# A change to a kernel

A Trainium2 kernel in Tile for eight cores. Each change is traced through the code before it is run; then its result is given, and at the end why.

## The inputs

From the reference program:

~~~python
D_MODEL = 2048
BATCH = 1
SEQ = 256
DEPTH = 1
CHUNK = 64
D_MIX = D_MODEL
D_ATTN = D_MIX // 2
D_POOL = D_MIX - D_ATTN
HEAD_DIM = 128
N_HEADS = D_ATTN // HEAD_DIM
POOL_WINDOWS = (2, 4, 8, 16)
N_POOL_GROUPS = len(POOL_WINDOWS)
POOL_GROUP_DIM = D_POOL // N_POOL_GROUPS
D_FF = ((8 * D_MODEL // 3 + 127) // 128) * 128
Q_BLOCK = 128
N_MOD = 9
D_IN_PROJ = 3 * D_ATTN + N_HEADS + D_POOL
EPS = 1e-6
kernel_name = "hybrid_fox_pool_macaron_block"
_drawn_inputs = setup_float32
def setup_float32(seed: int = 0) -> dict:
    key = jax.random.key(0)
    ks = jax.random.split(key, 20)
    L = DEPTH
    return {
        "x": _nrm(ks[0], (BATCH, SEQ, D_MODEL), 1.0),
        "c": _nrm(ks[1], (BATCH, D_MODEL), 1.0),
        "w_ada": _nrm(ks[2], (L, D_MODEL, N_MOD * D_MODEL), 0.5 * D_MODEL ** -0.5),
        "b_ada": _nrm(ks[3], (L, N_MOD * D_MODEL), 0.02),
        "ffn1_norm_g": 1.0 + _nrm(ks[4], (L, D_MODEL), 0.05),
        "ffn1_w_in": _nrm(ks[5], (L, D_MODEL, 2 * D_FF), D_MODEL ** -0.5),
        "ffn1_w_out": _nrm(ks[6], (L, D_FF, D_MODEL), D_FF ** -0.5),
        "mix_norm_g": 1.0 + _nrm(ks[7], (L, D_MODEL), 0.05),
        "w_in": _nrm(ks[8], (L, D_MODEL, D_IN_PROJ), D_MODEL ** -0.5),
        "b_forget": jax.random.uniform(ks[9], (L, N_HEADS), jnp.float32, 1.0, 4.0),
        "q_norm_g": 1.0 + _nrm(ks[10], (L, HEAD_DIM), 0.05),
        "k_norm_g": 1.0 + _nrm(ks[11], (L, HEAD_DIM), 0.05),
        "pool_w": _nrm(ks[12], (L, N_POOL_GROUPS, POOL_GROUP_DIM, POOL_GROUP_DIM), POOL_GROUP_DIM ** -0.5),
        "pool_scale": 1.0 + _nrm(ks[13], (L, D_POOL), 0.1),
        "w_out": _nrm(ks[14], (L, D_MIX, D_MODEL), D_MIX ** -0.5),
        "ffn2_norm_g": 1.0 + _nrm(ks[15], (L, D_MODEL), 0.05),
        "ffn2_w_in": _nrm(ks[16], (L, D_MODEL, 2 * D_FF), D_MODEL ** -0.5),
        "ffn2_w_out": _nrm(ks[17], (L, D_FF, D_MODEL), D_FF ** -0.5),
        "final_norm_g": 1.0 + _nrm(ks[18], (D_MODEL,), 0.05),
    }
def setup_float32(seed=0):
    import zlib
    import numpy as np
    out = dict(_drawn_inputs(seed))
    spreads = {}
    factors = {'b_ada': 2.884,
     'ffn1_norm_g': 7.48,
     'mix_norm_g': 5.109,
     'q_norm_g': 8.0,
     'k_norm_g': 8.0,
     'pool_scale': 2.864,
     'ffn2_norm_g': 7.303}
    for name, (base, spread) in spreads.items():
        noise = np.random.default_rng([zlib.crc32(name.encode()), seed]).standard_normal(out[name].shape)
        drawn = base * np.exp(spread * noise) if base else spread * noise
        out[name] = __import__('jax').numpy.asarray(drawn.astype(out[name].dtype))
    for name, factor in factors.items():
        out[name] = (out[name] * factor).astype(out[name].dtype)
    return out
def setup_inputs():
    return {k: jnp.asarray(v).astype(jnp.bfloat16) for k, v in setup_float32(0).items()}
~~~

## The kernel

This version passes the check below.

~~~python
import concourse.bass as bass
from concourse import mybir
BF = mybir.dt.bfloat16
F32 = mybir.dt.float32
I32 = mybir.dt.int32
AF = mybir.ActivationFunctionType
ALU = mybir.AluOpType
AX = mybir.AxisListType
GROUPS = [list(range(8))]
FF = 688
EPS = 1e-6
NEG = -1.0e30
KT = [(0, 115), (115, 115), (230, 115), (345, 115), (460, 114), (574, 114)]
CB = [(0, 256), (256, 256), (512, 176)]
AG_GROUPS = [[0, 1], [2], [3, 4], [5], [6, 7], [8]]
def input_shard_spec():
    a = ("core_a", "core_b", "hbm")
    return {
        "c": (None, a),
        "w_ada": (None, a, None),
        "ffn1_w_out": (None, a, None),
        "ffn2_w_out": (None, a, None),
        "b_forget": (None, a),
    }
def kernel(tc, ins, outs):
    nc = tc.nc
    out = outs[0]
    V, A, T, P = nc.vector, nc.scalar, nc.tensor, nc.gpsimd
    pid = nc.sync.partition_id()
    grp = pid // 2
    vgrp = nc.vector.partition_id() // 2
    def mm(o, l, r, start, stop):
        return T.matmul(o, l, r, start=start, stop=stop)
    with tc.sbuf_pool(name="const", bufs=1) as cp, tc.sbuf_pool(
        name="wts", bufs=1
    ) as wp, tc.sbuf_pool(name="act", bufs=1) as ap_, tc.psum_pool(
        name="ps", bufs=1
    ) as pp:
        def bank(i, shape=(128, 512), dt=F32, name="bk"):
            return pp.tile(list(shape), dt, name=f"{name}{i}", tag=f"b{i}", bufs=1)
        gall = cp.tile([36, 9, 512], BF, name="gall")
        gath = [gall[:, g[0] : g[-1] + 1, :] for g in AG_GROUPS]
        rs = [cp.tile([128, 2048], BF, name=f"rs{h}") for h in range(2)]
        hz = [cp.tile([128, 128, 16], BF, name=f"hz{h}") for h in range(2)]
        ofull = [hz[h][:].rearrange("p t k -> p (t k)").rearrange("p (r f) -> p r f", r=8) for h in range(2)]
        shared = [gall[:]] + [t[:] for t in rs + hz]
        coll = tc.collective(replica_groups=GROUPS, shared_outs=shared, sems=26)
        cc = coll.__enter__()
        nsem = [0]
        def send(dst, src, acquire=None, **pat):
            sem = cc.sems[nsem[0]]
            nsem[0] += 1
            inc = cc.remote_dma_broadcast_einops(dst, src, remote_sem=sem, **pat)
            cc.wait_inc(sem, inc, acquire=[acquire if acquire is not None else dst])
        man = tc.manual_schedule()
        man.__enter__()
        wdmas = []
        small = []
        def sync_after(d, inst, why):
            tc.add_manual_dep(
                d.ins,
                inst.ins.name,
                mybir.DependencyInfo(mybir.DependencyClass.Sync, mybir.DependencyReason.DATA),
                reason=why,
            )
        def wdma(o, i, rate=330.0, hold=None):
            d = nc.sync.dma_start(out=o, in_=i)
            n = 2
            for v in o.shape:
                n *= v
            ahead, j = 0.0, len(wdmas) - 1
            while j >= 0 and ahead < 2.4:
                ahead += wdmas[j][1]
                j -= 1
            if j >= 0:
                sync_after(d, wdmas[j][0], "queue depth")
            if hold is not None:
                sync_after(d, hold, "an exchange goes first")
            wdmas.append((d, n / rate / 1e3))
            if small and (len(wdmas) < 8 or len(wdmas) > 30):
                nc.sync.dma_start(**small.pop(0))
            return d
        xin, zns = [], []
        def load_x(h):
            t = wp.tile([128, 2048], BF, name=f"x{h}", tag="wo", bufs=6)
            zns.append(wp.tile([128, 2048], BF, name=f"zn{h}", tag="wo", bufs=6))
            for q in range(1 + h):
                n = 2048 // (1 + h)
                nc.sync.dma_start(
                    out=t[:, q * n : q * n + n],
                    in_=ins["x"][0, h * 128 : h * 128 + 128, q * n : q * n + n],
                )
            xin.append(t)
        ada_src = ins["w_ada"][0].rearrange("(k p) n -> p k n", p=128)
        ada_w = {}
        def load_ada(c, hold=None):
            t = wp.tile([128, 2, 2048], BF, name="ada", bufs=3)
            for q in range(4):
                wdma(
                    t[:, :, q * 512 : q * 512 + 512],
                    ada_src[:, :, c * 2048 + q * 512 : c * 2048 + q * 512 + 512],
                    hold=None if q else hold,
                )
            ada_w[c] = t
        def load_win(name, hold=None):
            src = ins[name][0].rearrange("(k p) (two n) -> p k two n", p=128, two=2)
            ts = []
            for k in range(16):
                t = wp.tile([128, 2, FF], BF, name="win", bufs=16)
                for a in range(2):
                    wdma(t[:, a, :], src[:, k, a, bass.ds(pid * FF, FF)], hold=hold if k == 1 and a == 0 else None)
                ts.append(t)
            return ts
        def load_wo(name, hold=None):
            src = ins[name][0]
            ts = [wp.tile([128, 2048], BF, name="wo", bufs=6) for _ in KT]
            def part(i, q, hold=None):
                o, n = KT[i]
                wdma(ts[i][0:n, q * 1024 : q * 1024 + 1024], src[o : o + n, q * 1024 : q * 1024 + 1024], hold=hold)
            if hold is None:
                for i in range(6):
                    part(i, 0)
                    part(i, 1)
                return ts
            for i in range(6):
                part(i, 0, None if i else hold)
            return ts, lambda hold: [part(i, 1, None if i else hold) for i in range(6)]
        cv = cp.tile([2, 128], BF, name="cv")
        A.dma_start(out=cv[:], in_=ins["c"][0, :].rearrange("(k p) -> k p", p=128))
        load_x(0)
        vecs = cp.tile([51, 128], BF, name="vecs")
        for i, n in enumerate(["ffn1_norm_g", "mix_norm_g", "ffn2_norm_g"]):
            small.append(dict(out=vecs[i * 16 : i * 16 + 16, :], in_=ins[n][0, :].rearrange("(k p) -> k p", p=128)))
        bsrc = ins["b_ada"][0, :].rearrange("(c a f) -> a c f", c=9, a=4)
        small.append(dict(out=gall[32:36, :, :], in_=bsrc[:, :, :]))
        small.append(dict(out=vecs[48:49, :], in_=ins["q_norm_g"][0:1, :]))
        small.append(dict(out=vecs[49:50, :], in_=ins["k_norm_g"][0:1, :]))
        small.append(dict(out=vecs[50:51, :], in_=ins["pool_scale"][0:1, bass.ds(pid * 128, 128)]))
        load_ada(0)
        load_ada(1)
        load_x(1)
        xo = ap_.tile([128, 2048], BF, name="y", bufs=2)
        small.append(
            dict(
                out=xo[0:32, :],
                in_=ins["x"][0].rearrange("(h r) d -> h r d", h=2)[:, bass.ds(pid * 16, 16), :],
            )
        )
        bfg = cp.tile([128, 1], BF, name="bfg")
        small.append(dict(out=bfg[:], in_=ins["b_forget"][0:1, 0:1].to_broadcast([128, 1])))
        gfin = cp.tile([128, 256], BF, name="gfin")
        vi = cp.tile([128, 128], F32, name="vi")
        P.iota(vi[:], [[1, 128]], base=0, channel_multiplier=-1, allow_small_or_imprecise_dtypes=True)
        ri = cp.tile([36, 1], I32, name="ri")
        P.iota(ri[:], [[0, 1]], base=0, channel_multiplier=1)
        fi = cp.tile([128, 128], F32, name="fi")
        P.iota(fi[:], [[1, 128]], base=1, channel_multiplier=0, allow_small_or_imprecise_dtypes=True)
        vm = cp.tile([128, 128], I32, name="vm")
        P.iota(vm[:], [[1, 128]], base=128, channel_multiplier=-1)
        bi = cp.tile([128, 128], F32, name="bi")
        P.iota(bi[:], [[1, 8], [0, 16]], base=0, channel_multiplier=0, allow_small_or_imprecise_dtypes=True)
        ident = cp.tile([128, 128], BF, name="ident")
        V.tensor_scalar(ident[:], vi[:], 0.0, None, op0=ALU.is_equal)
        rif = cp.tile([36, 1], F32, name="rif")
        V.tensor_scalar(ri[:], ri[:], 3, None, op0=ALU.bitwise_and)
        V.tensor_copy(rif[:], ri[:])
        sel4 = cp.tile([36, 4], BF, name="sel4")
        V.tensor_scalar(sel4[:], fi[0:36, 0:4], -1.0, rif[:, 0:1], op0=ALU.add, op1=ALU.is_equal)
        epsb = cp.tile([128, 1], F32, name="epsb")
        V.memset(epsb[:], EPS)
        def rsqrt_steps(dst, src, n, scale, E=V):
            w = ap_.tile([128, 2, n], F32, name=f"rsq{n}", bufs=4)
            m, t, y = w[:, 0, :], w[:, 1, :], dst
            E.tensor_scalar(m, src, -0.5 * scale, -0.5 * EPS, op0=ALU.mult, op1=ALU.add)
            yield
            E.tensor_scalar(
                y.bitcast(I32), m.bitcast(I32), -0.5, 519526879.0, op0=ALU.mult, op1=ALU.add
            )
            yield
            for _ in range(2):
                E.tensor_mul(t, y, y)
                yield
                E.tensor_mul(t, t, m)
                yield
                if E is V:
                    E.scalar_tensor_tensor(y, t, 1.5, y, op0=ALU.add, op1=ALU.mult)
                else:
                    E.tensor_scalar(t, t, 1.5, None, op0=ALU.add)
                    E.tensor_mul(y, y, t)
                yield
        def run(*steps):
            steps = list(steps)
            while steps:
                steps = [g for g in steps if next(g, g) is not g]
        def rsqrt(*a):
            run(rsqrt_steps(*a))
        zT = [None, None]
        ssx = cp.tile([128, 2, 4], F32, name="ssx")
        def prep_x(h):
            ss = ssx[:, h, :]
            zn, x = zns[h], xin[h]
            if h:
                A.activation(zn[:], x[:], AF.Square, accum_out=ss[:, 2:3])
                rsqrt(ss[:, 3:4], ss[:, 2:3], 1, 1.0 / 2048, P)
                return
            A.activation(zn[:, 0:1024], x[:, 0:1024], AF.Square, accum_out=ss[:, 0:1])
            V.scalar_tensor_tensor(
                zn[:, 1024:2048], x[:, 1024:2048], 1.0, x[:, 1024:2048],
                op0=ALU.mult, op1=ALU.mult, accum_out=ss[:, 1:2],
            )
            V.tensor_add(ss[:, 2:3], ss[:, 0:1], ss[:, 1:2])
            rsqrt(ss[:, 3:4], ss[:, 2:3], 1, 1.0 / 2048)
            scale_x(0)
        def scale_x(h):
            for g in range(2):
                c = slice(g * 1024, g * 1024 + 1024)
                V.tensor_scalar(zns[h][:, c], xin[h][:, c], ssx[:, h, 3:4], None, op0=ALU.mult)
        wz = cp.tile([128, 512], BF, name="wz")
        V.memset(wz[:], 0.5)
        def warm(n, b):
            pw = bank(b, name="warm")
            for _ in range(n):
                mm(pw[:], ident[:], wz[:], True, True)
        def prep_T(h, banks):
            ts = [bank(b, (128, 8, 128), BF, "zT") for b in banks]
            for k in range(16):
                T.transpose(ts[k % 2][:, k // 2, :], zns[h][:, k * 128 : k * 128 + 128], ident[:])
            zT[h] = ts
        pc = bank(5, (128, 2), BF, "pc")
        T.transpose(pc[:], cv[:], ident[0:2, 0:2])
        cact = cp.tile([128, 2], F32, name="cact")
        A.activation(cact[:], pc[:], AF.Silu)
        cb = cp.tile([128, 2, 32], BF, name="cb")
        A.activation(cb[:], cact[:].unsqueeze(2).to_broadcast([128, 2, 32]), AF.Copy)
        warm(8, 2)
        prep_x(0)
        prep_T(0, (6, 7))
        parts = {}
        chunk_of = {c: (i, j) for i, g in enumerate(AG_GROUPS) for j, c in enumerate(g)}
        def ada_mm(c, b, later=False):
            i, j = chunk_of[c]
            if j == 0:
                parts[i] = cp.tile([128, 2, 512], BF, name="part", bufs=2)
            pa = bank(b, name="pa")
            for k in range(2):
                for a in range(4):
                    last = T.matmul(
                        pa[32 * a : 32 * a + 32, :],
                        cb[:, k, :],
                        ada_w[c][:, k, a * 512 : a * 512 + 512],
                        start=k == 0,
                        stop=k == 1,
                        tile_position=(0, 32 * a),
                    )
            def finish(eng=A):
                if eng is A:
                    A.activation(parts[i][:, j, :], pa[:], AF.Copy)
                else:
                    V.tensor_copy(parts[i][:, j, :], pa[:])
                if j == len(AG_GROUPS[i]) - 1:
                    send(
                        gath[i][0:32, :, :].rearrange("p c f -> p (c f)"),
                        parts[i][0:128:32, 0 : j + 1, :].rearrange("p c f -> p (c f)"),
                        acquire=gath[i][0:32, :, :],
                        repeat="R a f -> S (R a) f",
                    )
            if later:
                return finish
            finish(V if c == 0 else A)
            return last
        ada_mm(0, 0)
        warm(3, 2)
        last = ada_mm(1, 1)
        win1 = load_win("ffn1_w_in", hold=last)
        pv = bank(5, (128, 51), BF, "pv")
        T.transpose(pv[:], vecs[:], ident[0:51, 0:51])
        gcol = cp.tile([128, 51], F32, name="gcol")
        V.tensor_copy(gcol[:], pv[:])
        prep_x(1)
        modc = cp.tile([128, 9, 16], F32, name="modc")
        def mods(i, b):
            g = AG_GROUPS[i]
            pm = bank(b, (128, 3, 16), F32, "pm")
            for j, c in enumerate(g):
                for q in range(4):
                    mm(pm[:, j, q:16:4], gath[i][:, j, q * 128 : q * 128 + 128], sel4[:], True, True)
            for j, c in enumerate(g):
                if c % 3 == 0:
                    V.tensor_copy(modc[:, c, :], pm[:, j, :])
                elif c % 3 == 1:
                    s = c // 3
                    V.scalar_tensor_tensor(
                        modc[:, c, :], pm[:, j, :], 1.0, gcol[:, s * 16 : s * 16 + 16],
                        op0=ALU.add, op1=ALU.mult,
                    )
                else:
                    V.tensor_scalar(modc[:, c, :], pm[:, j, :], 1.0 if c == 5 else 0.5, None, op0=ALU.mult)
        selA = cp.tile([36, 4, 128], BF, name="selA")
        V.tensor_copy(selA[:], sel4[:].unsqueeze(2).to_broadcast([36, 4, 128]))
        grow = cp.tile([128, 2048], F32, name="grow")
        def gate_row(i, a, b, factor):
            pg = bank(b, name="pg")
            mm(pg[:], selA[:, a, :], gath[i][:, 0, :], True, True)
            A.activation(grow[:, a * 512 : a * 512 + 512], pg[:], AF.Copy, scale=factor)
        warm(8, 0)
        mods(0, 2)
        h1 = [hz[h][:].rearrange("p t k -> p (t k)").rearrange("p (k t) -> p k t", k=16) for h in range(2)]
        def modulate(h):
            for k in range(16):
                src = zT[h][k % 2][:, k // 2, :]
                if k % 2 == 0:
                    V.tensor_scalar(
                        h1[h][:, k, :], src, modc[:, 1, k : k + 1], modc[:, 0, k : k + 1],
                        op0=ALU.mult, op1=ALU.add,
                    )
                else:
                    A.activation(
                        h1[h][:, k, :], src, AF.Identity,
                        scale=modc[:, 1, k : k + 1], bias=modc[:, 0, k : k + 1],
                    )
        modulate(0)
        scale_x(1)
        wo1 = load_wo("ffn1_w_out")
        load_ada(2)
        x32 = cp.tile([128, 2, 16, 16], F32, name="x32")
        def own_x(b):
            px = bank(b, (128, 16, 32), BF, "px")
            for k in range(16):
                T.transpose(px[:, k, :], xo[0:32, k * 128 : k * 128 + 128], ident[0:32, 0:32])
            V.tensor_copy(x32[:], px[:].rearrange("p k (h t) -> p h t k", h=2))
        def ffn_in(pw, lhs, w, k):
            for (o, n), p in zip(CB, pw):
                mm(p[:, 0 : 2 * n], lhs(k), w[k][:, :, o : o + n], k == 0, k == 15)
        def ffn_act(pw):
            a = ap_.tile([128, FF], BF, name="actv", bufs=2)
            for (o, n), p in zip(CB, pw):
                s = ap_.tile([128, 256], F32, name="silu", bufs=2)
                A.activation(s[:, 0:n], p[:, 0:n], AF.Silu)
                V.tensor_mul(a[:, o : o + n], s[:, 0:n], p[:, n : 2 * n])
            return a
        def ffn_T1(a, b):
            pt = bank(b, (128, 3, 128), BF, "pt")
            aT = ap_.tile([128, 6, 128], BF, name="actT", bufs=2)
            for i in range(3):
                o, n = KT[i]
                T.transpose(pt[0:n, i, :], a[:, o : o + n], ident[:])
            A.activation(aT[0:115, 0:3, :], pt[0:115], AF.Copy)
            return aT
        def ffn_T2(a, aT, b):
            pt = bank(b, (128, 3, 128), BF, "pt")
            for i in range(3, 6):
                o, n = KT[i]
                T.transpose(pt[0:n, i - 3, :], a[:, o : o + n], ident[:])
            V.tensor_copy(aT[0:114, 4:6, :], pt[0:114, 1:3, :])
            V.tensor_copy(aT[0:115, 3, :], pt[0:115, 0, :])
        def evac(y, j, p, gated=False):
            c = slice(j * 512, j * 512 + 512)
            if gated:
                V.tensor_mul(y[:, c], p, grow[:, c])
            elif j % 2:
                V.tensor_copy(y[:, c], p)
            else:
                A.activation(y[:, c], p, AF.Copy)
        def y_tile():
            return ap_.tile([128, 2048], BF, name="y", bufs=2)
        def rs_send(h, y, i):
            c = slice(i * 1024, i * 1024 + 1024)
            send(rs[h][:, c], y[:, c], rearrange="R (S t) f -> S (R t) f", sizes={"t": 16})
        sel16 = cp.tile([128, 16], BF, name="sel16")
        ones = cp.tile([128, 128], F32, name="ones")
        identf = cp.tile([128, 128], F32, name="identf")
        def view(bk):
            return bk[:, 0:256].rearrange("p (t k) -> p t k", k=16)
        def chain1(h, s, bk):
            t = ap_.tile([128, 16, 16], F32, name="t3", bufs=1)
            q = ap_.tile([128, 16, 16], F32, name="sq", bufs=2)
            r = ap_.tile([128, 16], F32, name="red", bufs=2)
            ps = view(bk)
            for k in range(16):
                mm(ps[:, :, k], rs[h][:, k * 128 : k * 128 + 128], sel16[:], True, True)
            V.tensor_mul(t[:], ps, modc[:, 3 * s + 2, :].unsqueeze(1).to_broadcast([128, 16, 16]))
            V.tensor_add(x32[:, h], x32[:, h], t[:])
            V.tensor_mul(q[:], x32[:, h], x32[:, h])
            V.tensor_reduce(r[:], q[:], axis=AX.X, op=ALU.add)
            return r
        bc = lambda c: modc[:, c, :].unsqueeze(1).to_broadcast([128, 16, 16])
        def chain2(h, s, bk, r, *beside, scaled=True):
            mm(bk[:, 256:272], ones[:], r[:], True, True)
            rr = ap_.tile([128, 16], F32, name="rr", bufs=2)
            xs = ap_.tile([128, 16, 16], F32, name="xs", bufs=2)
            if scaled:
                V.tensor_mul(xs[:], x32[:, h], bc(3 * s + 4))
            run(rsqrt_steps(rr[:], bk[:, 256:272], 16, 1.0 / 2048), *beside)
            return rr, xs, scaled
        def chain3_steps(h, s, rr, xs, scaled):
            hl = ap_.tile([128, 16, 16], BF, name="hl", bufs=2)
            if not scaled:
                V.tensor_mul(xs[:], x32[:, h], bc(3 * s + 1))
                yield
            V.tensor_mul(xs[:], xs[:], rr[:].unsqueeze(2).to_broadcast([128, 16, 16]))
            yield
            V.tensor_add(hl[:], xs[:], bc(3 * s))
            send(
                hz[h][:].rearrange("p t k -> p (t k)").rearrange("p (r f) -> p r f", r=8),
                hl[:].rearrange("p t k -> p (t k)"),
                acquire=hz[h][:],
                repeat="R p f -> S p R f",
            )
            yield
        def chain3(h, s, rr):
            run(chain3_steps(h, s, *rr))
        lh1 = [lambda k, h=h: h1[h][:, k, :] for h in range(2)]
        lhh = [lambda k, h=h: hz[h][:, :, k] for h in range(2)]
        wA = [bank(i, name="w") for i in (0, 1, 2)]
        wB = None
        kb = 0
        for k in range(16):
            ffn_in(wA, lh1[0], win1, k)
            if k == 3:
                prep_T(1, (3, 4))
                modulate(1)
            if k in (7, 9, 11, 13):
                if wB is None:
                    wB = [bank(i, name="w") for i in (3, 4, 5)]
                ffn_in(wB, lh1[1], win1, kb)
                kb += 1
        aA = ffn_act(wA)
        V.tensor_scalar(vm[:], vm[:], 15, None, op0=ALU.bitwise_and)
        V.tensor_scalar(sel16[:], vm[:, 0:16], 0.0, None, op0=ALU.is_equal)
        V.memset(ones[:], 1.0)
        V.tensor_scalar(identf[:], vi[:], 0.0, None, op0=ALU.is_equal)
        s2 = cp.tile([128, 128], F32, name="s2")
        V.tensor_scalar(s2[:], vm[:], 0.0, None, op0=ALU.is_equal)
        def fill1(n):
            nonlocal kb
            for _ in range(n):
                if kb < 16:
                    ffn_in(wB, lh1[1], win1, kb)
                    kb += 1
        fill1(3)
        aTA = ffn_T1(aA, 7)
        fill1(1)
        ffn_T2(aA, aTA, 6)
        fill1(1)
        own_x(7)
        oA = [bank(i, name="o") for i in (0, 1, 2, 6)]
        def out_k(o, aT, w, k, js=range(4)):
            n = KT[k][1]
            for j in js:
                last = mm(o[j][:], aT[0:n, k, :], w[k][0:n, j * 512 : j * 512 + 512], k == 0, k == 5)
            return last
        for k in range(4):
            out_k(oA, aTA, wo1, k)
        load_ada(3)
        load_ada(4)
        yA = y_tile()
        for j in range(4):
            out_k(oA, aTA, wo1, 4, [j])
            out_k(oA, aTA, wo1, 5, [j])
            evac(yA, j, oA[j][:])
            if j % 2:
                rs_send(0, yA, j // 2)
        fill1(1)
        ada_mm(2, 7)
        fill1(16)
        aB = ffn_act(wB)
        ada_mm(3, 7)
        mods(1, 0)
        cA = bank(6, name="chain")
        rA = chain1(0, 0, cA)
        ada_mm(4, 1)
        aTB = ffn_T1(aB, 0)
        ffn_T2(aB, aTB, 2)
        warm(4, 3)
        rrA = chain2(0, 0, cA, rA, scaled=False)
        wqkv = wp.tile([128, 16, 3, 128], BF, name="wqkv")
        wu = wp.tile([128, 16, 257], BF, name="wu")
        msrc = ins["w_in"][0].rearrange("(k p) n -> p k n", p=128)
        wdma(wu[:, :, 256:257], msrc[:, :, bass.ds(pid + 3072, 1)])
        qsrc = ins["w_in"][0][:, 0:3072].rearrange("(k p) (three n) -> p k three n", p=128, three=3)
        for k in range(0, 16, 4):
            for i in range(3):
                wdma(wqkv[:, k : k + 4, i, :], qsrc[:, k : k + 4, i, bass.ds(pid * 128, 128)], 180.0)
            wdma(wu[:, k : k + 4, 0:256], msrc[:, k : k + 4, bass.ds(grp * 256 + 3080, 256)])
        wpool = wp.tile([128, 2, 128], BF, name="wpool")
        wdma(
            wpool[:],
            ins["pool_w"][0].rearrange("g (i c) d -> c (g i) d", i=2)[
                :, bass.ds(grp * 2, 2), bass.ds((pid % 2) * 128, 128)
            ],
        )
        wmo = wp.tile([128, 2, 2048], BF, name="wmo", bufs=1)
        for i in range(2):
            for q in range(2):
                wdma(
                    wmo[:, i, q * 1024 : q * 1024 + 1024],
                    ins["w_out"][0, bass.ds(pid * 128 + i * 1024, 128), q * 1024 : q * 1024 + 1024],
                )
        def out_j(y, h, aT, w, j, b):
            o = bank(b, name="o")
            for k in range(6):
                n = KT[k][1]
                mm(o[:], aT[0:n, k, :], w[k][0:n, j * 512 : j * 512 + 512], k == 0, k == 5)
            evac(y, j, o[:])
        load_ada(5)
        scr = cp.tile([128, 1], F32, name="scr")
        def exp_table():
            A.activation(scr[:], epsb[:], AF.Exp)
        yB = y_tile()
        out_j(yB, 1, aTB, wo1, 0, 3)
        mods(2, 5)
        chain3(0, 1, rrA)
        out_j(yB, 1, aTB, wo1, 1, 4)
        rs_send(1, yB, 0)
        out_j(yB, 1, aTB, wo1, 2, 3)
        out_j(yB, 1, aTB, wo1, 3, 4)
        rs_send(1, yB, 1)
        exp_table()
        warm(3, 0)
        tri = cp.tile([128, 2, 128], BF, name="tri")
        V.tensor_scalar(tri[:, 0, :], vi[:], 0.0, None, op0=ALU.is_ge)
        V.memset(tri[:, 1, :], 1.0)
        cmask = cp.tile([128, 128], BF, name="cmask")
        V.tensor_scalar(cmask[:], vi[:], 0.0, NEG, op0=ALU.is_gt, op1=ALU.mult)
        nb = cp.tile([128, 1], F32, name="nb")
        V.tensor_copy(nb[:], bfg[:])
        gq = cp.tile([128, 1], F32, name="gq")
        V.tensor_scalar(gq[:], gcol[:, 48:49], 128.0**-0.5, None, op0=ALU.mult)
        wt = cp.tile([128, 4], F32, name="wt")
        for g in range(4):
            V.memset(wt[:, g : g + 1], float(2 << g))
        wc = cp.tile([128, 3], F32, name="wc")
        V.tensor_copy(wc[:, 0:1], wt[:, bass.ds(vgrp, 1)])
        V.reciprocal(wc[:, 1:2], wc[:, 0:1])
        V.tensor_scalar(wc[:, 2:3], wc[:, 0:1], -128.0, None, op0=ALU.add)
        band = cp.tile([128, 3, 128], BF, name="band")
        bt = cp.tile([128, 2, 128], F32, name="bt")
        V.tensor_scalar(bt[:, 0, :], vi[:], wc[:, 0:1], None, op0=ALU.is_lt)
        V.scalar_tensor_tensor(bt[:, 0, :], vi[:], 0.0, bt[:, 0, :], op0=ALU.is_ge, op1=ALU.mult)
        V.scalar_tensor_tensor(band[:, 1, :], bt[:, 0, :], wc[:, 1:2], ident[:], op0=ALU.mult, op1=ALU.subtract)
        V.tensor_scalar(bt[:, 1, :], fi[:], wc[:, 0:1], None, op0=ALU.min)
        V.reciprocal(bt[:, 1, :], bt[:, 1, :])
        V.tensor_mul(bt[:, 0, :], bt[:, 0, :], bt[:, 1, :])
        V.tensor_sub(band[:, 0, :], bt[:, 0, :], ident[:])
        V.tensor_scalar(band[:, 2, :], vi[:], wc[:, 2:3], wc[:, 1:2], op0=ALU.is_lt, op1=ALU.mult)
        kT = cp.tile([128, 2, 128], BF, name="kT")
        vv = cp.tile([128, 2, 128], BF, name="vv")
        uu = cp.tile([128, 2, 256], BF, name="uu")
        nlf = cp.tile([128, 2, 2, 128], BF, name="nlf")
        def qkvu_banks(b0, b1):
            return bank(b0, name="pq"), bank(b1, (128, 257), F32, "pu")
        def qkvu(h, pq, pu, k0, k1):
            for k in range(k0, k1):
                mm(pq[:, 0:384], lhh[h](k), wqkv[:, k, :, :].rearrange("p a f -> p (a f)"), k == 0, k == 15)
                mm(pu[:], lhh[h](k), wu[:, k, :], k == 0, k == 15)
        def attn1(h, pq, pu):
            ss = ap_.tile([128, 4], F32, name="ssq", bufs=2)
            junk = ap_.tile([128, 2, 128], F32, name="junk", bufs=2)
            z = ap_.tile([128, 8], F32, name="zf", bufs=2)
            for i in range(2):
                A.activation(junk[:, i, :], pq[:, i * 128 : i * 128 + 128], AF.Square, accum_out=ss[:, i : i + 1])
            V.tensor_scalar(z[:, 0:1], pu[:, 256:257], nb[:, 0:1], -1.0, op0=ALU.add, op1=ALU.mult)
            V.scalar_tensor_tensor(z[:, 1:2], z[:, 0:1], -1.0, z[:, 0:1], op0=ALU.mult, op1=ALU.max)
            yield rsqrt_steps(ss[:, 2:4], ss[:, 0:2], 2, 1.0 / 128)
            A.activation(z[:, 2:3], z[:, 1:2], AF.Exp, scale=-1.0)
            A.activation(z[:, 2:3], z[:, 2:3], AF.Ln, bias=1.0)
            A.activation(z[:, 4:5], z[:, 0:1], AF.Exp, scale=0.0)
            qk = ap_.tile([128, 2, 128], BF, name="qk", bufs=2)
            V.tensor_scalar(qk[:, 0, :], pq[:, 0:128], ss[:, 2:3], None, op0=ALU.mult)
            V.tensor_scalar(qk[:, 1, :], pq[:, 128:256], ss[:, 3:4], None, op0=ALU.mult)
            yield
            V.scalar_tensor_tensor(z[:, 3:4], z[:, 0:1], 0.0, z[:, 2:3], op0=ALU.max, op1=ALU.add)
            V.tensor_copy(nlf[:, h, 0, :], z[:, 3:4].to_broadcast([128, 128]))
            yield qk, z
        def attn2(h, qk, z, pq, pu, b, bk):
            pt = [bank(i, (128, 128), BF, "pqt") for i in (b, bk)]
            for i in range(2):
                T.transpose(pt[i][:], qk[:, i, :], ident[:])
            qT = ap_.tile([128, 128], BF, name="qT", bufs=2)
            V.tensor_scalar(qT[:], pt[0][:], gq[:, 0:1], None, op0=ALU.mult)
            A.activation(kT[:, h, :], pt[1][:], AF.Copy, scale=gcol[:, 49:50])
            A.activation(uu[:, h, :], pu[:, 0:256], AF.Copy)
            V.tensor_sub(nlf[:, h, 1, :], z[:, 3:4].to_broadcast([128, 128]), nlf[:, h, 0, :])
            V.tensor_copy(vv[:, h, :], pq[:, 256:384])
            return qT
        def attn3(h, qT, b):
            n = h + 1
            N = 128 * n
            S = bank(b, (128, 256), F32, "S")
            tr2 = tri[:].rearrange("p a b -> p (a b)")
            for lo in range(2):
                mm(S[:, 0:N], nlf[:, 0, lo, :], tr2[:, 0:N], lo == 0, False)
                if h:
                    mm(S[:, 128:256], nlf[:, 1, lo, :], tri[:, 0, :], False, False)
            mm(S[:, N - 128 : N], ident[:], cmask[:], False, False)
            mm(S[:, 0:N], qT[:], kT[:, 0:n, :].rearrange("p a b -> p (a b)"), False, True)
            st = ap_.tile([128, 4], F32, name="st", bufs=2)
            V.tensor_reduce(st[:, 0:1], S[:, 0:N], axis=AX.X, op=ALU.max, negate=True)
            pr = ap_.tile([128, 256], F32, name="pr", bufs=1)
            A.activation(pr[:, 0:N], S[:, 0:N], AF.Exp, bias=st[:, 0:1], accum_out=st[:, 1:2])
            V.reciprocal(st[:, 2:3], st[:, 1:2])
            pn = ap_.tile([128, 2, 128], BF, name="pn", bufs=2)
            V.tensor_scalar(pn[:, 0:n, :].rearrange("p a b -> p (a b)"), pr[:, 0:N], st[:, 2:3], None, op0=ALU.mult)
            return pn
        def pool1(h, mixT, b1, b2):
            pp1 = bank(b1, (128, 2, 128), F32, "pp1")
            for i in range(2):
                mm(pp1[:, i, :], uu[:, h, i * 128 : i * 128 + 128], band[:, h, :], True, h == 0)
                if h:
                    mm(pp1[:, i, :], uu[:, 0, i * 128 : i * 128 + 128], band[:, 2, :], False, True)
            pT = ap_.tile([128, 2, 128], BF, name="pT", bufs=2)
            A.activation(pT[:], pp1[:], AF.Copy)
            pp2 = bank(b2, (128, 128), F32, "pp2")
            for i in range(2):
                mm(pp2[:], wpool[:, i, :], pT[:, i, :], i == 0, i == 1)
            A.activation(mixT[:, 1, :], pp2[:], AF.Copy, scale=gcol[:, 50:51])
        def attn4(h, pn, b1):
            n = h + 1
            ppt = bank(b1, (128, 2, 128), BF, "ppt")
            for i in range(n):
                T.transpose(ppt[:, i, :], pn[:, i, :], ident[:])
            pnT = ap_.tile([128, 2, 128], BF, name="pnT", bufs=2)
            V.tensor_copy(pnT[:, 0:n, :], ppt[:, 0:n, :])
            return pnT
        def attn5(h, pnT, mixT, b2):
            n = h + 1
            po = bank(b2, (128, 128), F32, "po")
            for i in range(n):
                mm(po[:], vv[:, i, :], pnT[:, i, :], i == 0, i == n - 1)
            V.tensor_copy(mixT[:, 0, :], po[:])
        def mix_out(h, mixT, banks, between=lambda j: None):
            y = y_tile()
            for j in range(4):
                o = bank(banks[j % len(banks)], name="o")
                for k in (1, 0):
                    last = mm(o[:], mixT[:, k, :], wmo[:, k, j * 512 : j * 512 + 512], k == 1, k == 0)
                evac(y, j, o[:])
                if j % 2:
                    rs_send(h, y, j // 2)
                between(j)
            return last
        def mix_tile():
            return ap_.tile([128, 2, 128], BF, name="mixT", bufs=2)
        pqA, puA = qkvu_banks(0, 1)
        qkvu(0, pqA, puA, 0, 13)
        cB = bank(6, name="chain")
        rB = chain1(1, 0, cB)
        load_ada(6)
        load_ada(7)
        qkvu(0, pqA, puA, 13, 16)
        a1 = attn1(0, pqA, puA)
        normA = next(a1)
        rrB = chain2(1, 0, cB, rB, normA)
        next(a1)
        chain3(1, 1, rrB)
        qkA, zA = next(a1)
        pqB, puB = qkvu_banks(3, 2)
        warm(6, 4)
        fin5 = ada_mm(5, 6, True)
        load_ada(8)
        win2 = load_win("ffn2_w_in")
        warm(4, 5)
        qTA = attn2(0, qkA, zA, pqA, puA, 4, 7)
        warm(2, 5)
        pnA = attn3(0, qTA, 5)
        fin5(V)
        mA = mix_tile()
        pool1(0, mA, 4, 7)
        ptA = attn4(0, pnA, 4)
        qkvu(1, pqB, puB, 0, 2)
        attn5(0, ptA, mA, 6)
        qkvu(1, pqB, puB, 2, 4)
        mix_out(0, mA, (0, 1, 4, 5))
        ada_mm(6, 7)
        qkvu(1, pqB, puB, 4, 5)
        ada_mm(7, 6)
        mods(3, 0)
        qkvu(1, pqB, puB, 5, 12)
        cA = bank(6, name="chain")
        rA = chain1(0, 1, cA)
        qkvu(1, pqB, puB, 12, 16)
        b1 = attn1(1, pqB, puB)
        normB = next(b1)
        mods(4, 7)
        rrA = chain2(0, 1, cA, rA, normB)
        chain3(0, 2, rrA)
        next(b1)
        qkB, zB = next(b1)
        fin8 = ada_mm(8, 7, True)
        warm(4, 0)
        fin8(A)
        qTB = attn2(1, qkB, zB, pqB, puB, 5, 4)
        warm(3, 0)
        pnB = attn3(1, qTB, 5)
        mB = mix_tile()
        pool1(1, mB, 7, 3)
        wA = [bank(i, name="w") for i in (0, 1, 2)]
        ffA = lambda *ks: [ffn_in(wA, lhh[0], win2, k) for k in ks]
        ptB = attn4(1, pnB, 7)
        ffA(0)
        attn5(1, ptB, mB, 3)
        ffA(1)
        mix_out(1, mB, (4, 5, 7, 3))
        wo2 = load_wo("ffn2_w_out")
        ffA(2)
        for j in range(4):
            gate_row(5, j, (4, 5)[j % 2], 0.5)
            ffA(3 + j)
        A.activation(scr[:], epsb[:], AF.Silu)
        xf = cp.tile([128, 2, 256], F32, name="xf")
        def rows_copy(h):
            xc = ap_.tile([128, 2, 8, 16], F32, name="xc", bufs=1)
            V.tensor_copy(xc[:], x32[:, h].rearrange("p t (b j) -> p j b t", j=2))
            return xc
        def rows_mm(h, xc, b):
            pr = bank(b, (128, 256), F32, "rows")
            for j in range(2):
                mm(pr[:, j * 128 : j * 128 + 128], xc[:, j].rearrange("p b t -> p (b t)"), identf[:], True, True)
            V.tensor_copy(xf[:, h, :], pr[:])
        xcA = rows_copy(0)
        ffA(7, 8)
        rows_mm(0, xcA, 5)
        ffA(9)
        cB = bank(6, name="chain")
        rB = chain1(1, 1, cB)
        ffA(10, 11)
        rrB = chain2(1, 1, cB, rB)
        ffA(12)
        ffA(13)
        chain3(1, 2, rrB)
        for b in range(8):
            nc.sync.dma_start(
                out=gfin[b * 16 : b * 16 + 16, :],
                in_=ins["final_norm_g"][b * 256 : b * 256 + 256].unsqueeze(0).to_broadcast([16, 256]),
            )
        ffA(14)
        ffA(15)
        xcB = rows_copy(1)
        aA = ffn_act(wA)
        rows_mm(1, xcB, 4)
        kb = 0
        wB = [bank(i, name="w") for i in (3, 4, 5)]
        def fill2(n):
            nonlocal kb
            for _ in range(n):
                if kb < 16:
                    ffn_in(wB, lhh[1], win2, kb)
                    kb += 1
        fill2(2)
        aTA = ffn_T1(aA, 7)
        fill2(1)
        ffn_T2(aA, aTA, 6)
        fill2(1)
        def out_j(y, aT, w, j, b):
            o = bank(b, name="o")
            for k in range(6):
                n = KT[k][1]
                mm(o[:], aT[0:n, k, :], w[k][0:n, j * 512 : j * 512 + 512], k == 0, k == 5)
            evac(y, j, o[:], True)
        def fin_send(h, y, i):
            send(
                rs[h][64 * i : 64 * i + 64, :].rearrange("p (r f) -> p r f", r=8),
                y[:, i * 1024 : i * 1024 + 1024],
                acquire=rs[h][64 * i : 64 * i + 64, :],
                rearrange="R (S t) (b f) -> S (b t) R f", sizes={"t": 16, "b": 4},
            )
        yA = y_tile()
        for j in range(4):
            out_j(yA, aTA, wo2, j, (0, 1, 2, 7)[j])
            if j % 2:
                fin_send(0, yA, j // 2)
        def fin1(h, b):
            bk = bank(b, name="fin")
            mm(bk[:, 0:256], identf[:], xf[:, h, :], True, False)
            return bk
        def fin2(h, bk):
            for r in range(8):
                mm(bk[:, 0:256], ident[:], rs[h][:, r * 256 : r * 256 + 256], False, r == 7)
            junk = ap_.tile([128, 256], F32, name="junk", bufs=2)
            ss = ap_.tile([128, 2], F32, name="ssf", bufs=2)
            A.activation(junk[:], bk[:, 0:256], AF.Square, accum_out=ss[:, 0:1])
            return ss
        def fin3(h, bk, ss):
            mm(bk[:, 256:257], s2[:], ss[:, 0:1], True, True)
            rsqrt(ss[:, 1:2], bk[:, 256:257], 1, 1.0 / 2048)
            o = ap_.tile([128, 256], BF, name="on", bufs=2)
            V.scalar_tensor_tensor(o[:], bk[:, 0:256], ss[:, 1:2], gfin[:], op0=ALU.mult, op1=ALU.mult)
            send(ofull[h], o[:], acquire=hz[h][:], repeat="R (b t) f -> S (R t) b f", sizes={"t": 16})
        def fin4(h):
            for q in range(2):
                c = slice(q * 1024, q * 1024 + 1024)
                (nc.scalar if h and q else nc.sync).dma_start(
                    out=out[0, h * 128 : h * 128 + 128, c],
                    in_=ofull[h][:, q * 4 : q * 4 + 4, :].rearrange("p b f -> p (b f)"),
                )
        fill2(6)
        bkA = fin1(0, 6)
        ssA = fin2(0, bkA)
        fill2(4)
        fin3(0, bkA, ssA)
        fill2(16)
        fin4(0)
        aB = ffn_act(wB)
        warm(2, 1)
        aTB = ffn_T1(aB, 7)
        warm(2, 1)
        ffn_T2(aB, aTB, 6)
        yB = y_tile()
        bkB = fin1(1, 0)
        for j in range(4):
            out_j(yB, aTB, wo2, j, (3, 4)[j % 2])
            if j % 2:
                fin_send(1, yB, j // 2)
        warm(12, 1)
        ssB = fin2(1, bkB)
        fin3(1, bkB, ssB)
        fin4(1)
        man.__exit__(None, None, None)
        coll.__exit__(None, None, None)
~~~

## The check

Each version is built for the chip and then run in the instruction-level simulator with its race detector on. The run must end, and the outputs must be finite and agree with the reference within bounds. A version can fail by a data race, a semaphore race, a deadlock, NaN or inf, wrong values, a read of memory that it has not written, or a refusal by the build. The simulator fills memory that was never written with NaN and refuses most reads of bytes that still belong to an earlier tile. Tile gives a tile its slot at its first write; tiles of one tag take their slots in the order in which the code first writes them, while other ready work may be reordered; a deadlock over slots is found when the kernel is built.

## Change 1, to the kernel above

~~~diff
--- before.py
+++ after.py
@@ -171,7 +171,7 @@
         def rsqrt_steps(dst, src, n, scale, E=V):
             w = ap_.tile([128, 2, n], F32, name=f"rsq{n}", bufs=4)
             m, t, y = w[:, 0, :], w[:, 1, :], dst
-            E.tensor_scalar(m, src, -0.5 * scale, -0.5 * EPS, op0=ALU.mult, op1=ALU.add)
+            V.tensor_scalar(m, src, -0.5 * scale, -0.5 * EPS, op0=ALU.mult, op1=ALU.add)
             yield
             E.tensor_scalar(
                 y.bitcast(I32), m.bitcast(I32), -0.5, 519526879.0, op0=ALU.mult, op1=ALU.add
@@ -371,7 +371,7 @@
         identf = cp.tile([128, 128], F32, name="identf")
         def view(bk):
             return bk[:, 0:256].rearrange("p (t k) -> p t k", k=16)
-        def chain1(h, s, bk):
+        def chain1(h, s, bk, E=V):
             t = ap_.tile([128, 16, 16], F32, name="t3", bufs=1)
             q = ap_.tile([128, 16, 16], F32, name="sq", bufs=2)
             r = ap_.tile([128, 16], F32, name="red", bufs=2)
@@ -379,27 +379,29 @@
             for k in range(16):
                 mm(ps[:, :, k], rs[h][:, k * 128 : k * 128 + 128], sel16[:], True, True)
             V.tensor_mul(t[:], ps, modc[:, 3 * s + 2, :].unsqueeze(1).to_broadcast([128, 16, 16]))
-            V.tensor_add(x32[:, h], x32[:, h], t[:])
-            V.tensor_mul(q[:], x32[:, h], x32[:, h])
-            V.tensor_reduce(r[:], q[:], axis=AX.X, op=ALU.add)
-            return r
+            E.tensor_add(x32[:, h], x32[:, h], t[:])
+            E.tensor_mul(q[:], x32[:, h], x32[:, h])
+            def reduce():
+                V.tensor_reduce(r[:], q[:], axis=AX.X, op=ALU.add)
+                return r
+            return reduce() if E is V else reduce
         bc = lambda c: modc[:, c, :].unsqueeze(1).to_broadcast([128, 16, 16])
-        def chain2(h, s, bk, r, *beside, scaled=True):
+        def chain2(h, s, bk, r, *beside, scaled=True, E=V):
             mm(bk[:, 256:272], ones[:], r[:], True, True)
             rr = ap_.tile([128, 16], F32, name="rr", bufs=2)
             xs = ap_.tile([128, 16, 16], F32, name="xs", bufs=2)
             if scaled:
-                V.tensor_mul(xs[:], x32[:, h], bc(3 * s + 4))
-            run(rsqrt_steps(rr[:], bk[:, 256:272], 16, 1.0 / 2048), *beside)
+                E.tensor_mul(xs[:], x32[:, h], bc(3 * s + 4))
+            run(rsqrt_steps(rr[:], bk[:, 256:272], 16, 1.0 / 2048, E), *beside)
             return rr, xs, scaled
-        def chain3_steps(h, s, rr, xs, scaled):
+        def chain3_steps(h, s, rr, xs, scaled, E=V):
             hl = ap_.tile([128, 16, 16], BF, name="hl", bufs=2)
             if not scaled:
-                V.tensor_mul(xs[:], x32[:, h], bc(3 * s + 1))
+                E.tensor_mul(xs[:], x32[:, h], bc(3 * s + 1))
                 yield
-            V.tensor_mul(xs[:], xs[:], rr[:].unsqueeze(2).to_broadcast([128, 16, 16]))
+            E.tensor_mul(xs[:], xs[:], rr[:].unsqueeze(2).to_broadcast([128, 16, 16]))
             yield
-            V.tensor_add(hl[:], xs[:], bc(3 * s))
+            E.tensor_add(hl[:], xs[:], bc(3 * s))
             send(
                 hz[h][:].rearrange("p t k -> p (t k)").rearrange("p (r f) -> p r f", r=8),
                 hl[:].rearrange("p t k -> p (t k)"),
@@ -407,8 +409,8 @@
                 repeat="R p f -> S p R f",
             )
             yield
-        def chain3(h, s, rr):
-            run(chain3_steps(h, s, *rr))
+        def chain3(h, s, rr, E=V):
+            run(chain3_steps(h, s, *rr, E=E))
         lh1 = [lambda k, h=h: h1[h][:, k, :] for h in range(2)]
         lhh = [lambda k, h=h: hz[h][:, :, k] for h in range(2)]
         wA = [bank(i, name="w") for i in (0, 1, 2)]
@@ -561,7 +563,7 @@
                 A.activation(junk[:, i, :], pq[:, i * 128 : i * 128 + 128], AF.Square, accum_out=ss[:, i : i + 1])
             V.tensor_scalar(z[:, 0:1], pu[:, 256:257], nb[:, 0:1], -1.0, op0=ALU.add, op1=ALU.mult)
             V.scalar_tensor_tensor(z[:, 1:2], z[:, 0:1], -1.0, z[:, 0:1], op0=ALU.mult, op1=ALU.max)
-            yield rsqrt_steps(ss[:, 2:4], ss[:, 0:2], 2, 1.0 / 128)
+            yield rsqrt_steps(ss[:, 2:4], ss[:, 0:2], 2, 1.0 / 128, P if h else V)
             A.activation(z[:, 2:3], z[:, 1:2], AF.Exp, scale=-1.0)
             A.activation(z[:, 2:3], z[:, 2:3], AF.Ln, bias=1.0)
             A.activation(z[:, 4:5], z[:, 0:1], AF.Exp, scale=0.0)
@@ -641,29 +643,38 @@
             return last
         def mix_tile():
             return ap_.tile([128, 2, 128], BF, name="mixT", bufs=2)
+        xf = cp.tile([128, 2, 256], F32, name="xf")
+        def rows_copy(h):
+            xc = ap_.tile([128, 2, 8, 16], F32, name="xc", bufs=1)
+            P.tensor_copy(xc[:], x32[:, h].rearrange("p t (b j) -> p j b t", j=2))
+            return xc
+        def rows_mm(h, xc, b):
+            pr = bank(b, (128, 256), F32, "rows")
+            for j in range(2):
+                mm(pr[:, j * 128 : j * 128 + 128], xc[:, j].rearrange("p b t -> p (b t)"), identf[:], True, True)
+            V.tensor_copy(xf[:, h, :], pr[:])
         pqA, puA = qkvu_banks(0, 1)
         qkvu(0, pqA, puA, 0, 13)
         cB = bank(6, name="chain")
-        rB = chain1(1, 0, cB)
+        reduceB = chain1(1, 0, cB, P)
         load_ada(6)
         load_ada(7)
         qkvu(0, pqA, puA, 13, 16)
         a1 = attn1(0, pqA, puA)
-        normA = next(a1)
-        rrB = chain2(1, 0, cB, rB, normA)
+        run(next(a1))
         next(a1)
-        chain3(1, 1, rrB)
+        rB = reduceB()
         qkA, zA = next(a1)
         pqB, puB = qkvu_banks(3, 2)
         warm(6, 4)
-        fin5 = ada_mm(5, 6, True)
+        ada_mm(5, 5)
         load_ada(8)
         win2 = load_win("ffn2_w_in")
-        warm(4, 5)
+        warm(2, 4)
         qTA = attn2(0, qkA, zA, pqA, puA, 4, 7)
-        warm(2, 5)
+        rrB = chain2(1, 0, cB, rB, E=P)
+        chain3(1, 1, rrB, P)
         pnA = attn3(0, qTA, 5)
-        fin5(V)
         mA = mix_tile()
         pool1(0, mA, 4, 7)
         ptA = attn4(0, pnA, 4)
@@ -675,7 +686,9 @@
         qkvu(1, pqB, puB, 4, 5)
         ada_mm(7, 6)
         mods(3, 0)
-        qkvu(1, pqB, puB, 5, 12)
+        qkvu(1, pqB, puB, 5, 10)
+        ada_mm(8, 5)
+        qkvu(1, pqB, puB, 10, 12)
         cA = bank(6, name="chain")
         rA = chain1(0, 1, cA)
         qkvu(1, pqB, puB, 12, 16)
@@ -686,14 +699,17 @@
         chain3(0, 2, rrA)
         next(b1)
         qkB, zB = next(b1)
-        fin8 = ada_mm(8, 7, True)
-        warm(4, 0)
-        fin8(A)
+        xcA = rows_copy(0)
+        gate_row(5, 0, 0, 0.5)
+        warm(3, 1)
         qTB = attn2(1, qkB, zB, pqB, puB, 5, 4)
-        warm(3, 0)
+        gate_row(5, 1, 0, 0.5)
+        gate_row(5, 2, 1, 0.5)
         pnB = attn3(1, qTB, 5)
         mB = mix_tile()
         pool1(1, mB, 7, 3)
+        rows_mm(0, xcA, 4)
+        gate_row(5, 3, 1, 0.5)
         wA = [bank(i, name="w") for i in (0, 1, 2)]
         ffA = lambda *ks: [ffn_in(wA, lhh[0], win2, k) for k in ks]
         ptB = attn4(1, pnB, 7)
@@ -702,42 +718,24 @@
         ffA(1)
         mix_out(1, mB, (4, 5, 7, 3))
         wo2 = load_wo("ffn2_w_out")
-        ffA(2)
-        for j in range(4):
-            gate_row(5, j, (4, 5)[j % 2], 0.5)
-            ffA(3 + j)
+        ffA(2, 3, 4, 5, 6)
         A.activation(scr[:], epsb[:], AF.Silu)
-        xf = cp.tile([128, 2, 256], F32, name="xf")
-        def rows_copy(h):
-            xc = ap_.tile([128, 2, 8, 16], F32, name="xc", bufs=1)
-            V.tensor_copy(xc[:], x32[:, h].rearrange("p t (b j) -> p j b t", j=2))
-            return xc
-        def rows_mm(h, xc, b):
-            pr = bank(b, (128, 256), F32, "rows")
-            for j in range(2):
-                mm(pr[:, j * 128 : j * 128 + 128], xc[:, j].rearrange("p b t -> p (b t)"), identf[:], True, True)
-            V.tensor_copy(xf[:, h, :], pr[:])
-        xcA = rows_copy(0)
-        ffA(7, 8)
-        rows_mm(0, xcA, 5)
-        ffA(9)
         cB = bank(6, name="chain")
         rB = chain1(1, 1, cB)
-        ffA(10, 11)
+        ffA(7, 8, 9)
         rrB = chain2(1, 1, cB, rB)
-        ffA(12)
-        ffA(13)
         chain3(1, 2, rrB)
         for b in range(8):
             nc.sync.dma_start(
                 out=gfin[b * 16 : b * 16 + 16, :],
                 in_=ins["final_norm_g"][b * 256 : b * 256 + 256].unsqueeze(0).to_broadcast([16, 256]),
             )
-        ffA(14)
+        ffA(10, 11)
+        xcB = rows_copy(1)
+        ffA(12, 13, 14)
+        rows_mm(1, xcB, 4)
         ffA(15)
-        xcB = rows_copy(1)
         aA = ffn_act(wA)
-        rows_mm(1, xcB, 4)
         kb = 0
         wB = [bank(i, name="w") for i in (3, 4, 5)]
         def fill2(n):
~~~

### Trace

1. Hunks in order.
- `rsqrt_steps`: the first `tensor_scalar` moves from `E` to `V`; tags rsq1, rsq2, rsq16.
- `chain1`/`chain2`/`chain3`: gain `E`; the reduction may be returned as a closure. Tiles t3, sq, red, rr, xs, hl, x32.
- `attn1`: rsqrt runs on `P` for h=1; tile ssq.
- `xf`, `rows_copy`, `rows_mm` move up; the copy goes to `P`.
- First-half attention: chain (1,0) runs on `P`, its chain2/chain3 move after `attn2(0)`; `ada_mm(5,5)` evacuates at once; warm counts change.
- `ada_mm(8,5)` moves into the second qkvu; bank 5.
- `gate_row` and `rows_mm(0)` move before ffn2; banks 0, 1, 4.
- Tail: ffA batches, chain (1,1) and `rows_copy(1)`/`rows_mm(1)` regroup; banks 6, 4.

2. rsqrt on `P`: does GpSimd meet PSUM? In chain2 the source is `bk[:, 256:272]`, PSUM. It is read only by `V.tensor_scalar(m, src, ...)`. After that `m`, `t` and `y` are SBUF: slices of `w`, and `rr`. The Trainium skill (PSUM) bars GpSimd from PSUM, and that bar is respected. The `E is V` branch keeps `scalar_tensor_tensor` off `P`; the alternative adds 1.5 to t and multiplies, the same value. `prep_x(1)` now has V write m and P read it, a tracked tile dependency. V there waits for x1, whose load precedes win1's held loads, so no cycle forms.

3. chain1 with `P`: `V.tensor_mul(t[:], ps, ...)` still reads the bank on V. `E.tensor_add` and `E.tensor_mul` take x32, t and q, all fp32 SBUF. chain3 on P uses xs, modc and rr with step-0 broadcasts and a bf16 output hl; xs, modc, rr and hl are all SBUF. Does P need data that another Q7 core wrote in its previous instruction? Every op keeps partition p to partition p, so the GPSIMD page's stale-read case does not arise.

4. Call shapes. `chain3(1, 1, rrB, P)` expands to `chain3_steps(1, 1, rr, xs, True, E=P)`. `chain2(1, 0, cB, rB, E=P)` leaves `beside` empty. `chain1(..., P)` returns `reduce`, and `rB = reduceB()` runs before chain2. Generator a1: the first `next` gives the rsqrt generator, consumed by `run`; the second emits exp, ln and qk; the third returns `qk, z`. Each yield is matched. For b1, `normB` is run inside chain2(0,1) before the second `next(b1)` reads `ss[:, 2:3]`.

5. Does moving chain2(1,0) leave bank 6 taken by a newer tile first? cB holds bank 6 from chain1(1,0). Between it and chain2 the banks used are 4 (warm), 5 (`ada_mm(5, 5)`), and 4 and 7 (`attn2`). Bank 6's old user, `ada_mm(5, 6, True)`, is gone. The next bank 6 tile is po in attn5, after V has read 256:272. Closed: tile order matches use order.

6. Remaining banks, first half. Bank 5: pm of `mods(2, 5)`, then ada 5 (read by A), S, the o of mix_out j=3, ada 8, then pt of attn2(1), then S. Bank 4: warm, pt, pp1, ppt, o j=2, pt (kT), rows, then mix_out(1). Bank 7: pt, pp2, ada 6, pm of mods(4), pp1, ppt, o. Every reader is emitted before the next tile's first write.

7. Second half. Bank 0: o j=0, pm of mods(3), pg a=0, pg a=1, then wA. Bank 1: o j=1, warm(3,1), pg a=2, pg a=3, then wA. Bank 2 is puB until `uu` is copied in attn2(1), then wA. Bank 3 is pqB until `vv` is copied, then pp2, po, o. `rows_mm(1, xcB, 4)` precedes the first `fill2`, which first writes wB's bank 4. No tile is overtaken.

8. Who fills the moved reads? `gate_row(5, ...)` needs `gath[5]`: chunk 8 is sent by `ada_mm(8, 5)`, since A evacuates at once and j=0 is the group's last. Rows 32:36 come from the early b_ada load. All four a=0..3 write grow before `evac(..., True)`. ada_w[8]: with bufs=3, load 8 reuses chunk 5's slot, and `ada_mm(5, 5)` stands before `load_ada(8)`, so the load can start. part has bufs=2: group 5 takes group 3's slot, whose send was issued earlier. mods(3) reads chunk 5 after its send, and mods(4) precedes bc(7).

9. Rows. `rows_copy(0)` follows chain1(0,1), the last update of `x32[:, 0]`; `rows_copy(1)` follows chain1(1,1). xc has bufs=1: xcA's reader `rows_mm(0)` is emitted before xcB's first write. identf was built during ffn1. xf is allocated once, only earlier, so space is unchanged.

10. Could a remote write now overtake a reader, since chain3(1,1) is later? mix_out(1) sends into rs[1] only after hz[1] arrived from every core. Each core's hz[1] send follows PE's rs[1] reads through V (t), P (q), V (r), PE, V (m), P (hl). For hz[1], the send needs rs[1] from all cores, which follows their ffn1 use of h1[1]. chain3(0,2) needs all mix_out(0) sends, each after its core's qkvu(0). fin_send(0) needs hz[0] from all, hence after every chain1(0,1). ofull[h] follows every core's ffn2 reads through its fin_send. All are ordered by data.

11. Semaphores and cycles. Sends: 6 gathers, 8 reduce-scatters, 4 chain3, 4 fin_send and 2 fin3 make 24, within `sems=26`, each with its own index. The order of calls is identical on all cores. PE waits at `qkvu(1, pqB, puB, 0, 2)` for every core's chain3(1,1); nothing that send needs is emitted after it: reduce, the ones-matmul and the P steps all precede. The engine that issues sends is not shown. If it is P or SP, what lies ahead in its queue (P arithmetic, or ada 8 and win2 loads into slots already released) does not depend on the send.

12. Tile reuse. t3 has bufs=1: chain1(0,1)'s V write must wait for P's add from chain1(1,0), emitted long before. red, sq, rr, xs and hl have two slots, and the calls alternate without interleaving. `r` of chain1(1,0) is first written late, but no other red tile is written in between.

13. Weighing. No fault was found. The riskiest new access is P's rsqrt on a PSUM-sourced variance in chain2, closed by `V.tensor_scalar(m, src, ...)`. Next is bank 6 held across attn2(0), closed by `ada_mm(5, 5)`. The forecast is a pass, with residual doubt about GpSimd forms the builder might refuse.

Verdict before the run: it passes the check (chance of passing: 87 in 100).

### Result

The version passed the check.

## Why change 1 passed

A near version deadlocked:

~~~text
concourse.bass_interp.DeadlockException: Deadlock detected!
Tile ada_950 (needed by I-951, InstDMACopy from kernel.py::67) is waiting for a slot of tag 'ada' (without tag= or offset=, a tile's tag is its name) of pool 'wts' (bufs=3); all of that tag's slots are held by ada_741, ada_890, ada_895.
Tile pa6_941 (needed by I-942, InstMatmult from kernel.py::247) is waiting for a slot of tag 'b6' of pool 'ps' (bufs=1); all of that tag's slots are held by chain6_867.
If the tiles on a line above must be live at the same time, raise bufs= for their tag or give some of them another tag.
[cut]
~~~

From that version to this one:

~~~diff
--- before.py
+++ after.py
@@ -668,13 +668,12 @@
         pqB, puB = qkvu_banks(3, 2)
         warm(6, 4)
-        fin5 = ada_mm(5, 6, True)
+        ada_mm(5, 5)
         load_ada(8)
         win2 = load_win("ffn2_w_in")
-        warm(4, 5)
+        warm(2, 4)
         qTA = attn2(0, qkA, zA, pqA, puA, 4, 7)
         rrB = chain2(1, 0, cB, rB, E=P)
         chain3(1, 1, rrB, P)
         pnA = attn3(0, qTA, 5)
-        fin5(V)
         mA = mix_tile()
         pool1(0, mA, 4, 7)
~~~

The place most easily broken is bank 6. `reduceB = chain1(1, 0, cB, P)` fills `cB` there, but `chain2`, which writes and reads `bk[:, 256:272]`, now comes only after `attn2(0, qkA, zA, pqA, puA, 4, 7)`. Tag `b6` has one slot, so no other bank 6 tile may be first written before `chain2` has used `cB`. The protecting line is `ada_mm(5, 5)`. The next new bank 6 tile is `po`, from `attn5(0, ptA, mA, 6)`, after `chain2`.

The near version kept `ada_mm(5, 6, True)`. Its message says `pa6_941` waits for `b6`, held by `chain6_867`. That tile cannot be released before `chain2`'s matmul, which the code puts behind the blocked matmul in PE order. The `ada_950` line is likely the same cycle: it is the `load_ada(8)` tile, and `ada_741`, `ada_890`, `ada_895` are then chunks 5, 6, 7. Chunk 5's slot frees only after its matmul.

Evacuating at once matters too: `attn3(0, qTA, 5)` takes bank 5 before the removed `fin5(V)`, so a late finish on bank 5 would probably block there (not run).

In the original kernel `chain2` preceded `ada_mm(5, 6, True)`, which protected the same bank. The rule that a tag's slots bound its live tiles comes from the message.

The trace in hindsight. The forecast was right. Step 5 decided it, and step 8 covered the `ada` slot; step 13 ranked bank 6 second, behind GpSimd reading PSUM.

Step 5 is false in "the banks used are 4 (warm), 5 (`ada_mm(5, 5)`), and 4 and 7": `qkvu(0, pqA, puA, 13, 16)` also writes banks 0 and 1 in that interval. Bank 6 remains untouched.

Recounted, the sends are 6 + 8 + 4 + 4 + 2 = 24, as step 11 says.

Step 11 rested on the unshown engine that issues sends. The pass settles, for build and simulator, the doubt over GpSimd forms and the possible cycle there. It settles nothing about the chip.

To carry over. When a chain's later stage is moved down while its PSUM tile stays live in a one-slot tag, list each first write to that bank between the two stages, and check whether a later load waits for the slot of a weight tile that such a matmul reads, since that load then blocks with it.
